# A change to a kernel

A Trainium2 kernel in Tile. Each change is traced through the code before it is run; then its result is given, and at the end why.

## The inputs

From the reference program:

~~~python
D_MODEL = 1024
BATCH = 1
SEQ = 1024
DEPTH = 2
BLOCK_Q = 128
EPS = 1e-6
NEG_INF = -1e30
ROPE_THETA = 10000.0
MLA_HEADS = 8
MLA_Q_RANK = 256
MLA_KV_RANK = 128
MLA_NOPE = 64
MLA_ROPE = 32
MLA_QK = MLA_NOPE + MLA_ROPE
MLA_V = 64
SB_HEADS = 8
SB_DIM = 64
SB_WIDTH = SB_HEADS * SB_DIM
FOX_HEADS = 16
FOX_DIM = 64
FOX_WIDTH = FOX_HEADS * FOX_DIM
D_FF = ((8 * D_MODEL // 3 + 255) // 256) * 256
EVEN_IN = MLA_Q_RANK + MLA_KV_RANK + MLA_ROPE + 3 * SB_WIDTH
EVEN_OUT = MLA_HEADS * MLA_V + SB_WIDTH
ODD_IN = 3 * FOX_WIDTH + FOX_HEADS
ODD_OUT = FOX_WIDTH
kernel_name = 'hybrid_mla_stickbreaking_fox_block'
_drawn_inputs = setup_inputs
def setup_inputs(seed: int = 0) -> dict:
    key = jax.random.key(seed)
    ks = iter(jax.random.split(key, 32))
    def dense(shape):
        return jax.random.normal(next(ks), shape, jnp.float32) * shape[0] ** -0.5
    def gain(n):
        return 1.0 + 0.1 * jax.random.normal(next(ks), (n,), jnp.float32)
    x = jax.random.normal(next(ks), (BATCH, SEQ, D_MODEL), jnp.float32)
    offsets = jax.random.randint(next(ks), (BATCH, 1), 0, SEQ, dtype=jnp.int32)
    positions = (offsets + jnp.arange(SEQ, dtype=jnp.int32)[None, :]).astype(jnp.int32)
    return {
        'x': x,
        'positions': positions,
        'l0_attn_norm': gain(D_MODEL),
        'l0_w_in': dense((D_MODEL, EVEN_IN)),
        'l0_mla_q_a_norm': gain(MLA_Q_RANK),
        'l0_mla_w_q_up': dense((MLA_Q_RANK, MLA_HEADS * MLA_QK)),
        'l0_mla_kv_a_norm': gain(MLA_KV_RANK),
        'l0_mla_w_kv_up': dense((MLA_KV_RANK, MLA_HEADS * (MLA_NOPE + MLA_V))),
        'l0_mla_q_norm': gain(MLA_QK),
        'l0_mla_k_norm': gain(MLA_QK),
        'l0_w_o': dense((EVEN_OUT, D_MODEL)),
        'l0_ffn_norm': gain(D_MODEL),
        'l0_w_gate': dense((D_MODEL, D_FF)),
        'l0_w_up': dense((D_MODEL, D_FF)),
        'l0_w_down': dense((D_FF, D_MODEL)),
        'l1_attn_norm': gain(D_MODEL),
        'l1_w_in': dense((D_MODEL, ODD_IN)),
        'l1_fox_f_bias': 3.0 + 0.5 * jax.random.normal(next(ks), (FOX_HEADS,), jnp.float32),
        'l1_fox_q_norm': gain(FOX_DIM),
        'l1_fox_k_norm': gain(FOX_DIM),
        'l1_w_o': dense((ODD_OUT, D_MODEL)),
        'l1_ffn_norm': gain(D_MODEL),
        'l1_w_gate': dense((D_MODEL, D_FF)),
        'l1_w_up': dense((D_MODEL, D_FF)),
        'l1_w_down': dense((D_FF, D_MODEL)),
    }
def setup_inputs(seed=0):
    import zlib
    import numpy as np
    out = dict(_drawn_inputs(seed))
    spreads = {}
    factors = {'l0_mla_q_a_norm': 5.447,
     'l0_mla_kv_a_norm': 3.097,
     'l0_mla_q_norm': 4.685,
     'l0_mla_k_norm': 4.721,
     'l1_attn_norm': 2.751,
     'l1_fox_q_norm': 5.196,
     'l1_fox_k_norm': 5.103}
    for name, (base, spread) in spreads.items():
        noise = np.random.default_rng([zlib.crc32(name.encode()), seed]).standard_normal(out[name].shape)
        drawn = base * np.exp(spread * noise) if base else spread * noise
        out[name] = __import__('jax').numpy.asarray(drawn.astype(out[name].dtype))
    for name, factor in factors.items():
        out[name] = (out[name] * factor).astype(out[name].dtype)
    return out
~~~

## The kernel

This version passes the check below. Parts that the changes do not touch are left out, as marked.

~~~python
import math
from contextlib import ExitStack
import numpy as np
import concourse.bass as bass
import concourse.tile as tile
from concourse import mybir
F32 = mybir.dt.float32
F32R = mybir.dt.float32r
BF16 = mybir.dt.bfloat16
I32 = mybir.dt.int32
AF = mybir.ActivationFunctionType
ALU = mybir.AluOpType
AX = mybir.AxisListType
PSUM = bass.MemoryType.PSUM
DRAM = bass.MemoryType.DRAM
P = 128
T = 1024
H = 512
EPS = 1e-6
NEG = -1e30
NB = T // P
VW = 65
DOWN = (3, 3, 3, 2)
ORDER = (1, 6, 5, 7, 2, 4, 3)
MU = (62, 2, 2)
BUFS = {"b4": 28, "TA": 3, "TB": 3, "C": 6, "hA": 2, "hB": 2, "r1": 1, "U2": 1, "U3": 1, "rs0": 1, "rs1": 1, "raw": 6, "S": 3, "wo": 5,
        "M": 2, "m8": 2, "mr": 2, "rd": 2, "rr": 2}
BANKS = {"pa": 2, "pb": 2, "pc": 2, "pd": 2}
AR = {"Sm": ("pa", "pb", "pc"), "sm": ("pa", "pb", "pc"), "St": ("pa", "pb", "pc")}
LAG = 12
RLAG = 7
MOFF = 56
PRE = 2
AMD = {(6, 0), (7, 0)}
FGT = 7
LATE = (0,)
PESQ = (0, 16)
EB4 = 3
SQT = "C"
VPRE = 6
GA = {0: (0, 2), 8: (0, 2), 16: (0, 1, 2, 3), 24: (0, 2)}
ROT = {"f": 2, "m": 2}
HK0 = (63, 70, 80)
HK1 = (127, 134, 144)
RINGS = {"T": ("TA", "TB"), "mt": ("S", "TB"), "hl": ("hA", "hB"), "hm": ("hA",), "s": ("hB", "b4"), "m": ("hA", "b4", "hB", "b4"), "f": ("hA", "b4", "hB", "b4"),
         "Ex": ("TA", "TB", "b4"), "Ey": ("TA", "TB", "raw"), "Ez": ("TA", "raw", "TB", "S"), "Eb": ("TA", "b4", "TB", "b4"),
         "ba": ("pa",), "bb": ("pb",), "bc": ("pc",), "pm": ("pd",), "mu": ("pc",), "Ss": ("pa", "pb"),
         **AR}
MAGIC = 12582912.0
PI_A, PI_B, PI_C = 6.28125, 1.9350051879882812e-3, 3.0199159819567529e-7
CST = {}
# ... lines 52 to 56 left out
CSTW = _off
CSTP = CST["ceil"][1]
class Steps:
    def __init__(self, gen, n, each):
        self.gen, self.due, self.each = gen, {}, each
        self.steps = range(0, n)
    def run(self, t):
        if t == self.steps[-1]:
            for _ in self.gen:
                pass
        elif t % self.each == 0:
            next(self.gen, None)
class Heads:
    def __init__(self, k, ph, n, lag, first, second, load, vsrc, oS, hooks={}, keep=False):
        self.hooks, self.keep = hooks, keep
        self.k, self.ph, self.n, self.lag, self.first, self.second, self.load = k, ph, n, lag, first, second, load
        self.vsrc, self.oS = vsrc, oS
        self.st, self.fix, self.due, self.ob = {}, {}, {}, {}
        self.steps = range(-3, n * NB + lag + 8 + 2 * RLAG)
    def later(self, k, f, *args):
        self.due.setdefault(self.step + k, []).append((f, args))
    def run(self, t):
# ... lines 79 to 96 left out
        if 0 <= h < n:
            self.first(st[h], (b + ROT.get(self.ph, 0)) % NB, b)
        if 0 <= g < n:
            self.second(st[g], c)
# ... lines 101 to 104 left out
def drive(*streams):
    at = min(s.steps[0] + o for s, o in streams)
    end = max(s.steps[-1] + o for s, o in streams)
    for t in range(at, end + 1):
        for s, o in streams:
            if t - o in s.steps:
                s.run(t - o)
    assert not any(s.due for s, _ in streams)
class Trunk:
    def __init__(self, tc, I, out):
        self.tc, self.nc, self.I, self.out = tc, tc.nc, I, out
        self.turn = {}
        self.rings = dict(RINGS)
    def tl(self, tag, name, shape=(P, H), dt=F32):
        if tag in self.rings:
            tag = self.ring(tag)
        return self.big.tile(list(shape), dt, name=name, tag=tag, bufs=BUFS[tag])
    def ring(self, name):
        tags = self.rings[name]
        self.turn[name] = n = self.turn.get(name, -1) + 1
        self.last = tags[n % len(tags)]
        return self.last
    def hl(self, name, shape=(P, 2, H), dt=F32R, ring="hl"):
        return self.tl(ring, name, shape, dt)
    def bank(self, name, shape=(P, H), ring="St"):
        return self.ps.tile(list(shape), F32, name=name, tag=self.ring(ring), bufs=BANKS[self.last])
    def split(self, hi, lo, src, sign=1.0):
        nc = self.nc
        if sign == 1.0:
            nc.scalar.activation(hi, src, AF.Copy)
            nc.vector.tensor_tensor(lo, src, hi.bitcast(F32), ALU.subtract)
        else:
            nc.scalar.activation(hi, src, AF.Copy, scale=sign)
            nc.vector.scalar_tensor_tensor(lo, src, sign, hi.bitcast(F32), ALU.mult, ALU.subtract)
    def add(self, o, a, b, pool=False):
        (self.nc.gpsimd if pool else self.nc.vector).tensor_tensor(o, a, b, ALU.add)
    def gadd(self, o, a, b, op):
        return self.nc.gpsimd.tensor_tensor(o, a, b, op)
    def load(self, dst, src):
        return self.nc.sync.dma_start(dst, src)
    def constants(self, es):
        tc, nc, I = self.tc, self.nc, self.I
        cp = self.cp
        c = cp.tile([P, CSTP], F32, name="cst")
        self.load(c, I["cst"][:, 0:CSTP])
        m = self.hl("cstm", (P, CSTW - CSTP), F32)
        self.load(m, I["cst"][:, CSTP:CSTW])
        self.c = lambda n: c[:, CST[n][0]:CST[n][1]]
        def cm(n):
            return m[:, CST[n][0] - CSTP:CST[n][1] - CSTP]
        self.ident = self.c("ident")
        self.identb = cp.tile([P, P], BF16, name="identb")
        nc.vector.tensor_copy(self.identb, self.ident)
        self.ceil = self.c("ceil")
        self.zi = cp.tile([P, H], F32, name="zi")
        nc.vector.memset(self.zi, 0.0)
        nc.vector.tensor_copy(self.zi[:, H - P:H], self.ident)
        self.maskk = cp.tile([P, 2 * P], BF16, name="maskkb")
        nc.vector.tensor_copy(self.maskk, cm("maskk"))
        self.maskq = cp.tile([P, P], BF16, name="maskqb")
        nc.vector.tensor_scalar(self.maskq, self.ceil, 0.0, None, ALU.min)
        self.blk = cp.tile([P, 2, 32], F32R, name="blkr")
        nc.vector.tensor_copy(self.blk, cm("blk").rearrange("p (a b) -> p a b", a=2))
        self.rblk = cp.tile([P, 32], F32R, name="rblkr")
        nc.vector.tensor_copy(self.rblk, cm("rblk"))
        self.kblk = cp.tile([P, 32], F32R, name="kblkr")
        nc.vector.tensor_copy(self.kblk, cm("kblk"))
        self.oner = cp.tile([P, P], F32R, name="oner")
        nc.vector.tensor_scalar(self.oner, self.ident, 0.0, 1.0, ALU.mult, ALU.add)
        self.one = self.oner.bitcast(F32)
        self.eps = cp.tile([P, 1], F32, name="eps")
        nc.vector.memset(self.eps, EPS)
        g = cp.tile([P, I["gains"].shape[1]], F32, name="gains")
        self.load(g, I["gains"])
        self.g = g
        self.gq = cp.tile([P, 3], F32, name="gq")
        nc.vector.tensor_scalar(self.gq[:, 0:2], g[:, 35:37], 96 ** -0.5, None, ALU.mult)
        nc.vector.tensor_scalar(self.gq[:, 2:3], g[:, 39:40], 0.125, None, ALU.mult)
        self.gn = cp.tile([P, 2], F32, name="gn")
        nc.vector.tensor_scalar(self.gn[:, 0:1], self.gq[:, 2:3], -1.0, None, ALU.mult)
        nc.vector.tensor_scalar(self.gn[:, 1:2], g[:, 40:41], -1.0, None, ALU.mult)
        self.half = cp.tile([P, P], F32R, name="halfr")
        nc.vector.tensor_copy(self.half, cm("half"))
        self.dr = es.enter_context(tc.tile_pool(name="dram", bufs=1, space=DRAM))
    def rstd(self, out, ps, n, tag="T"):
        nc = self.nc
        rows = ps.shape[0]
        y = self.tl(tag, "y", ps.shape)
        out = y if out is None else out
        t = self.tl(tag, "t", ps.shape)
        nc.scalar.activation(y, ps, AF.Abs_reciprocal_sqrt, bias=self.eps[0:rows], scale=1.0 / n)
        nc.vector.scalar_tensor_tensor(t, y, -0.5 / n, y, ALU.mult, ALU.mult)
        nc.vector.scalar_tensor_tensor(t, ps, n * EPS, t, ALU.add, ALU.mult)
        nc.vector.scalar_tensor_tensor(out, t, 1.5, y, ALU.add, ALU.mult)
        return out
    def xadds(self, xa, xb):
        X11, X12, X21, X22 = xa[0], xa[1], xb[0], xb[1]
        T1 = self.tl("T", "T1")
        self.gadd(T1, X12, X11, ALU.subtract)
        T2 = self.tl("T", "T2")
        self.gadd(T2, X22, T1, ALU.subtract)
        T3 = X12
        self.gadd(T3, X22, X12, ALU.subtract)
        T4 = self.tl("T", "T4")
        self.gadd(T4, T2, X21, ALU.subtract)
        return (1, X11), (6, T2), (5, T1), (7, T3), (2, X21), (4, T4), (3, X22)
    def xprep(self, X, i, xa, xb):
        self.xsplit(X, i, self.xadds(xa, xb))
    def xsplit(self, X, i, parts):
        for n, s in parts:
            t = self.tl("b4", "xo", (P, 2, H), F32R)
            X[n, i] = t
            self.split(t[:, 0], t[:, 1], s)
    def pair(self, w, nk, X, evac, first=None, acc=None):
        nc = self.nc
        raw = []
        for b in range(4):
            t = self.tl("raw", "raw", (P, 4, P))[:, 0:nk]
            self.load(t, w[:, b])
            raw.append(t)
        A11, A12, A21, A22 = raw
        def s(name):
            return self.tl("S", name, (P, 4, P))[:, 0:nk]
        S1 = s("S1")
        self.gadd(S1, A21, A22, ALU.add)
        S2 = s("S2")
        self.gadd(S2, S1, A11, ALU.subtract)
        S3 = s("S3")
        self.gadd(S3, A11, A21, ALU.subtract)
        S4 = s("S4")
        self.gadd(S4, A12, S2, ALU.subtract)
        A = {}
        src = {1: A11, 6: S2, 5: S1, 7: S3, 2: A12, 4: A22, 3: S4}
        for n in ORDER:
            t = self.tl("hl" if first and n in ORDER[5:] else "wo", "wo", (P, 2, 4, P), F32R)
            self.split(t[:, 0, 0:nk], t[:, 1, 0:nk], src[n], -1.0 if n == 4 else 1.0)
            A[n] = t
        if first or acc is None:
            r1 = self.tl("r1", "r1")
            U2 = self.tl("U2", "U2")
            U3 = self.tl("U3", "U3")
        if first:
            return self.kmajor(A, X, first, evac, r1, U2, U3)
        ba, bb, bc = [self.bank(n, ring=n) for n in ("ba", "bb", "bc")]
        def prod(n, bank, first):
            m = 0
            for k in range(nk):
                for a, b in ((0, 0), (0, 1), (1, 0)):
                    nc.tensor.matmul(bank, A[n][:, a, k], X[n, k][:, b], start=first and m == 0,
                                     stop=m == 3 * nk - 1, skip_group_check=True)
                    m += 1
        if acc is not None:
            r = {}
            def plus(ti, hf, bank):
                if (ti, hf) not in r:
                    r[ti, hf] = acc(ti, hf)
                nc.vector.tensor_tensor(r[ti, hf], bank, r[ti, hf], ALU.add)
            prod(1, ba, True)
            plus(1, 1, ba)
            plus(1, 0, ba)
# ... lines 265 to 268 left out
            plus(1, 1, bc)
            prod(7, bb, False)
            plus(1, 1, bb)
            evac(1, 1, r[1, 1])
            prod(2, ba, False)
            plus(0, 0, ba)
            evac(0, 0, r[0, 0])
            prod(4, bb, False)
            plus(1, 0, bb)
            evac(1, 0, r[1, 0])
            prod(3, bc, False)
            plus(0, 1, bc)
            evac(0, 1, r[0, 1])
            return
        prod(1, ba, True)
        nc.scalar.copy(r1, ba)
        prod(6, bb, True)
        nc.vector.tensor_tensor(U2, bb, r1, ALU.add)
        prod(5, bc, True)
        prod(7, bb, False)
        nc.vector.tensor_tensor(U3, bb, r1, ALU.add)
        prod(2, ba, False)
        evac(0, 0, ba, None)
        evac(1, 1, bc, U3)
        prod(4, bb, False)
        evac(1, 0, bb, r1)
        prod(3, bc, False)
        evac(0, 1, bc, U2)
    def kmajor(self, A, X, ks, evac, r1, U2, U3):
        nc = self.nc
        bank = {n: self.bank(f"P{n}", ring=r) for n, r in
                ((1, "ba"), (6, "bb"), (5, "bc"), (7, "bb"), (2, "ba"), (4, "pm"), (3, "bc"))}
        for m, k in enumerate(ks):
            for n in ORDER:
                for i, (a, b) in enumerate(((0, 0), (0, 1), (1, 0))):
                    nc.tensor.matmul(bank[n], A[n][:, a, k], X[n, k][:, b], start=m == 0 and i == 0,
                                     stop=m == len(ks) - 1 and i == 2, skip_group_check=True)
        nc.scalar.copy(r1, bank[1])
        nc.vector.tensor_tensor(U2, bank[6], r1, ALU.add)
        nc.vector.tensor_tensor(U3, bank[7], U2, ALU.add)
        evac(0, 0, bank[2], r1)
        evac(1, 1, bank[5], U3)
        nc.vector.tensor_tensor(U2, bank[5], U2, ALU.add)
        evac(1, 0, bank[4], U3)
        evac(0, 1, bank[3], U2)
    def emul(self, out, bank, add, m):
        nc = self.nc
        if add is None:
            nc.vector.tensor_tensor(out, bank, m, ALU.mult)
        else:
            nc.vector.tensor_tensor(out, bank, add, ALU.add)
            self.gadd(out, out, m, ALU.mult)
    def spill_hl(self, dst, hf, c, lo_pool=False, swap=False, ring="hl", gain=None):
        nc = self.nc
        t = self.hl("sp", ring=ring)
        hi, lo = (t[:, 1], t[:, 0]) if swap else (t[:, 0], t[:, 1])
        nc.scalar.activation(hi, c, AF.Copy, scale=1.0 if gain is None else gain)
        if gain is not None:
            nc.vector.scalar_tensor_tensor(lo, c, gain, hi.bitcast(F32), ALU.mult, ALU.subtract)
        elif lo_pool:
            self.gadd(lo, c, hi.bitcast(F32), ALU.subtract)
        else:
            nc.vector.tensor_tensor(lo, c, hi.bitcast(F32), ALU.subtract)
        nc.sync.dma_start(dst.rearrange("l p t -> p l t")[:, :, hf * H:(hf + 1) * H], t.bitcast(F32))
    def entry(self, gcol):
        return {"X": {}, "g": gcol, "rs": [self.tl(f"rs{h}", f"rs{h}", dt=F32R if gcol == 16 else F32) for h in range(2)], "n": 0}
    def absorb(self, e, i, x, out=None):
        if e["g"] not in LATE:
            self.squares(e, x, out)
        nc = self.nc
        q = []
        for a, k in enumerate((i, i + 4)):
            row = []
            pr = self.hl("xg2", dt=F32) if out == "hl" else None
            for h in range(2):
                c = x[a][h]
                y = pr[:, h] if out == "hl" else self.tl("C", "xg")
                gain = self.g[:, e["g"] + k:e["g"] + k + 1]
                if 2 * a + h in GA[e["g"]]:
                    nc.scalar.activation(y, c, AF.Copy, scale=gain)
                else:
                    nc.vector.tensor_scalar(y, c, gain, None, ALU.mult)
                row.append(y)
            q.append(row)
        self.xprep(e["X"], i, q[0], q[1])
        if e["g"] in LATE:
            self.squares(e, x, out)
        if i == 3:
            self.norms(e)
    def squares(self, e, x, out):
        nc = self.nc
        for a in range(2):
            for h in range(2):
                first = e["n"] < 2
                pe = e["g"] in PESQ
                sq = e["rs"][h] if first and not pe else self.tl(SQT if out is True else "T", "sq")
                nc.scalar.activation(sq, x[a][h], AF.Square)
                if pe:
                    if e["n"] == 0:
                        e["pm"] = self.bank("pmr", ring="pm")
                    nc.tensor.matmul(e["pm"][64 * h:64 * h + 64], self.one[:, 0:64], sq, start=first, stop=e["n"] > 13,
                                     skip_group_check=True)
                elif not first:
                    self.add(e["rs"][h], e["rs"][h], sq)
                e["n"] += 1
    def eps_rows(self, e):
        nc = self.nc
        for h in range(2):
            v = self.tl("T", "ev", (64, H))
            nc.vector.tensor_scalar(v, e["pm"][64 * h:64 * h + 64], EPS / 1024, EPS * EPS, ALU.mult, ALU.add)
            t = e["rs"][h]
            nc.scalar.copy(t[0:64], v)
            nc.vector.tensor_tensor(t[64:P], v, t[0:64].bitcast(F32), ALU.subtract)
    def from_eps(self, em):
        nc = self.nc
        out = []
        for h in range(2):
            pm = self.bank("pme", ring="pm")
            nc.tensor.matmul(pm, self.oner, em[h], start=True, stop=True)
            n = 64 * EPS
            y = self.tl("T", "ye")
            t = self.tl("T", "te")
            nc.scalar.activation(y, pm, AF.Abs_reciprocal_sqrt, scale=1.0 / n)
            nc.vector.scalar_tensor_tensor(t, y, -0.5 / n, y, ALU.mult, ALU.mult)
            nc.vector.tensor_tensor(t, pm, t, ALU.mult)
            r = self.tl(f"rs{h}", f"rs{h}")
            nc.vector.scalar_tensor_tensor(r, t, 1.5, y, ALU.add, ALU.mult)
            out.append(r)
        return out
    def norms(self, e):
        if e["g"] == 16:
            return self.eps_rows(e)
        if e["g"] in PESQ:
            r = self.rstd(None, e["pm"], 1024)
            for h in range(2):
                for b in range(2):
                    self.nc.scalar.copy(e["rs"][h][64 * b:64 * b + 64], r[64 * h:64 * h + 64])
            return
        for h in range(2):
            t = self.hl("ahl")
            self.split(t[:, 0], t[:, 1], e["rs"][h])
            pm = self.bank("pmr", ring="pm")
            self.ssq_mm(pm, self.oner, t, True, True)
            self.rstd(e["rs"][h], pm, 1024)
    def enter(self, src, gcol):
        e = self.entry(gcol)
        for i in range(4):
            q = []
            for k in (i, i + 4):
                x = self.tl("b4" if i < EB4 else "hl", "x", (P, 2, H))
                for h in range(2):
                    self.load(x[:, h], src[k * P:(k + 1) * P, h * H:(h + 1) * H])
                q.append([x[:, 0], x[:, 1]])
            self.absorb(e, i, q, True)
        return e["X"], e["rs"]
    def sq_hl(self, c):
        nc = self.nc
        sq = self.tl("T", "sqh")
        nc.scalar.activation(sq, c, AF.Square)
        t = self.hl("sqhl")
        nc.vector.tensor_copy(t[:, 0], sq)
        self.gadd(t[:, 1], sq, t[:, 0].bitcast(F32), ALU.subtract)
        return t
    def ssq_mm(self, ps, lhsT, t, start, stop):
        nc = self.nc
        nc.tensor.matmul(ps, lhsT, t[:, 0], start=start, stop=False, skip_group_check=True)
        nc.tensor.matmul(ps, lhsT, t[:, 1], start=False, stop=stop, skip_group_check=True)
    def ssq_full(self, ps, lhsT, c, start, stop, tag="T"):
        sq = self.tl(tag, "sqf")
        self.nc.scalar.activation(sq, c, AF.Square)
        self.nc.tensor.matmul(ps, lhsT.bitcast(F32), sq, start=start, stop=stop, skip_group_check=True)
    def vtile(self, ring):
        t = self.hl("vhl", (P, 4, 2, 2, VW), ring=ring)
        for l in range(2):
            self.nc.gpsimd.memset(t[:, :, :, l, 64:VW].bitcast(F32), 1.0 - l)
        return t
    def v_rows(self, dst, hf, c):
        nc = self.nc
        pm = self.bank("pmv", (P, 4, 2, 64), ring="pm")
        for b in range(4):
            nc.tensor.transpose(pm[:, b].rearrange("p a d -> p (a d)"), c[:, b * P:(b + 1) * P], self.ident)
        t = self.vtile("hl")
        nc.scalar.activation(t[:, :, :, 0, 0:64], pm, AF.Copy)
        nc.vector.tensor_tensor(t[:, :, :, 1, 0:64], pm, t[:, :, :, 0, 0:64].bitcast(F32), ALU.subtract)
        nc.sync.dma_start(dst[:, hf * 4:hf * 4 + 4], t.bitcast(F32))
    def rope_tables(self):
        nc, I, d = self.nc, self.I, self.dr
        pos = d.tile([16, T], I32, name="posr")
# ... lines 457 to 463 left out
        for name, quarter in (("cos", 1), ("sin", 0)):
            k = self.tl("T", f"k{name}", (P, P))
            nc.vector.tensor_scalar(k, ang, 0.5 / math.pi, 0.25 * quarter, ALU.mult, ALU.add)
            nc.vector.tensor_scalar(k, k, MAGIC, None, ALU.add)
            nc.vector.tensor_scalar(k, k, MAGIC, None, ALU.subtract)
            r = self.tl("T", f"r{name}", (P, 2, P))
            r0 = r[:, 0]
# ... lines 471 to 478 left out
            sc = d.tile([2, 16, T], F32, name=f"{name}d")
# ... lines 480 to 482 left out
    def rope_load(self):
        out = []
        for sc, name in zip(self.tabs, ("cos", "sin")):
            t = self.tl("b4", name, (P, T))
            for i in range(4):
                self.load(t[32 * i:32 * i + 32], sc)
            out.append(t)
        self.cos, self.sin = out
    def rotate(self, out, src, hf):
        nc = self.nc
        sl = slice(hf * H, (hf + 1) * H)
        sw = self.tl("mt", "sw")
        nc.vector.stream_shuffle(sw, src, list(range(16, 32)) + list(range(16)))
        self.gadd(sw, sw, self.sin[:, sl], ALU.mult)
        self.gadd(out, src, self.cos[:, sl], ALU.mult)
        self.gadd(out, out, sw, ALU.add)
    def layer0_in(self):
        nc, I, tc = self.nc, self.I, self.tc
        d = self.dr
        self.mq = d.tile([6, 2, P, T], F32, name="mq")
        self.mk = d.tile([6, 2, P, T], F32, name="mk")
        self.sq = d.tile([4, 2, P, T], F32, name="sq")
        self.sk = d.tile([4, 2, P, T], F32, name="sk")
        self.vS = d.tile([8, P, NB, 2, 2, VW], F32, name="vS")
        X, rs = self.enter(I["xT"], 0)
        w = I["w0in"]
        craw = d.tile([2, P, T], F32, name="craw")
        kraw = d.tile([2, P, T], F32, name="kraw")
        def ev_raw(dst):
            def f(ti, hf, bank, add):
                c = self.tl("C", "c")
                self.emul(c, bank, add, rs[hf])
                nc.sync.dma_start(dst[ti, :, hf * H:(hf + 1) * H], c)
            return f
        def ev_hl(dst, j):
            def f(ti, hf, bank, add):
                c = self.tl("C", "c")
                self.emul(c, bank, add, rs[hf])
                self.spill_hl(dst[j + ti], hf, c)
            return f
        def ev_v(j):
            def f(ti, hf, bank, add):
                c = self.tl("C", "c")
                self.emul(c, bank, add, rs[hf])
                self.v_rows(self.vS[j + ti], hf, c)
            return f
        self.pair(w[0], 4, X, ev_raw(craw), first=(0, 1, 2, 3))
        self.rope_tables()
        self.pair(w[1], 4, X, ev_raw(kraw))
        for j in (0, 2):
            self.pair(w[2 + j // 2], 4, X, ev_hl(self.sq, j))
            if j == 0:
                self.latents(craw, kraw)
        for j in (0, 2):
            self.pair(w[4 + j // 2], 4, X, ev_hl(self.sk, j))
        for j in (0, 2):
            self.pair(w[6 + j // 2], 4, X, ev_v(4 + j))
        self.craw, self.kraw = craw, kraw
    def latents(self, craw, kraw):
        nc = self.nc
        self.nS = self.dr.tile([3, 2, P, 2, H], F32, name="nS")
        for i, n, src, gcol in ((0, 2, craw, 32), (2, 1, kraw, 34)):
            for h in range(2):
                ps = self.bank("psn", ring="pm")
                cs = []
                for k in range(n):
                    c = self.tl("C", "cs")
                    self.load(c, src[k, :, h * H:(h + 1) * H])
                    self.ssq_full(ps, self.one, c, k == 0, k == n - 1)
                    cs.append(c)
                r = self.rstd(None, ps, n * P)
                for k in range(n):
                    nc.vector.scalar_tensor_tensor(cs[k], cs[k], self.g[:, gcol + k:gcol + k + 1], r, ALU.mult, ALU.mult)
                    t = self.hl("nhl")
                    self.split(t[:, 0], t[:, 1], cs[k])
                    nc.sync.dma_start(self.nS[i + k, h], t.bitcast(F32))
    def mla_up(self):
        nc, I = self.nc, self.I
# ... lines 561 to 564 left out
        for j in range(3):
            t = self.tl("wo", "wqh", (P, 2, 2, 256), F32R)
            for i in range(2):
                wq = self.tl("mt", "wq", (P, 256))
                self.load(wq, I["wqup"][:, i, j * 256:(j + 1) * 256])
                self.split(t[:, 0, i], t[:, 1, i], wq)
            wqh.append(t)
        for j in range(2):
            t = self.tl("wo", "wkh", (P, 2, H), F32R)
            wk = self.tl("mt", "wk")
            self.load(wk, I["wkvup"][:, j * H:(j + 1) * H])
            self.split(t[:, 0], t[:, 1], wk)
            wkh.append(t)
        yield
        def normed(i, n, h):
            row = []
            for k in range(n):
                t = self.tl("b4", "n", (P, 2, H), F32R)
                self.load(t.bitcast(F32), self.nS[i + k, h])
                row.append(t)
            return row
        def up(wh, rhs):
            ps = self.bank("psu", ring="mu")
            n, m = 3 * len(rhs), 0
            for k, r in enumerate(rhs):
                for a, b in ((0, 0), (0, 1), (1, 0)):
                    nc.tensor.matmul(ps, wh(a, k), r[:, b], start=m == 0, stop=m == n - 1)
                    m += 1
            return ps
        def spread(rr, j):
            pb = self.bank("pb", ring="mu")
            nc.tensor.matmul(pb, sel[:, j], rr, start=True, stop=True)
            return pb
# ... lines 598 to 617 left out
        def place(h, which, g, us, rr):
            dst = self.mq if which == 0 else self.mk
            gq = self.gq if which == 0 else self.g[:, 37:39]
            u = us[0]
            nc.vector.tensor_scalar(u, u, gq[:, 1:2], None, ALU.mult)
            self.rotate(u, u, h)
            for n in (1, 2):
                nc.vector.scalar_tensor_tensor(us[n], us[n], gq[:, 0:1], spread(rr, n), ALU.mult, ALU.mult)
                self.spill_hl(dst[2 * g + n - 1], h, us[n], lo_pool=True, ring="hm")
            nc.vector.tensor_tensor(u, u, spread(rr, 0), ALU.mult)
            self.spill_hl(dst[4 + g], h, u, lo_pool=True, ring="hm")
# ... lines 629 to 666 left out
    def layer1_in(self, e):
        nc, I, tc = self.nc, self.I, self.tc
        d = self.dr
        self.fq = d.tile([8, 2, P, T], F32, name="fq")
        self.fk = d.tile([8, 2, P, T], F32, name="fk")
        self.vF = d.tile([8, P, NB, 2, 2, VW], F32, name="vF")
        X, em = e["X"], e["rs"]
# ... lines 674 to 699 left out
        def ev_v(j):
            def f(ti, hf, bank, add):
                c = self.tl("C", "c")
                self.emul(c, bank, add, rs[hf])
                self.v_rows(self.vF[j + ti], hf, c)
            return f
# ... lines 706 to 716 left out
    def forget(self, X, rs):
        nc, I, d = self.nc, self.I, self.dr
        self.crow = d.tile([2, 16, T], F32, name="crow")
        def ft(name, shape, dt=F32):
            return self.tl("T", name, shape, dt)
        wf = self.tl("T", "wf", (P, 8, 16))
# ... lines 723 to 725 left out
        self.split(wh[:, :, 0:16], wh[:, :, 32:48], wf)
        def mm(ps, n, base, start, stop):
            for k in range(4):
                for b in range(2):
                    nc.tensor.matmul(ps, wh[:, base + k], X[n, k][:, b], start=start and k == 0 and b == 0,
                                     stop=stop and k == 3 and b == 1, skip_group_check=True)
# ... lines 732 to 740 left out
        fz = d.tile([16, T], F32, name="fz")
        flog = d.tile([16, T], F32, name="flog")
# ... lines 743 to 754 left out
        nc.scalar.activation(e, e, AF.Exp, scale=-1.0)
# ... lines 756 to 759 left out
        nc.scalar.activation(u, l, AF.Exp, scale=-1.0)
# ... lines 761 to 764 left out
        last = self.cp.tile([16, 1], F32, name="flast")
        ncr = d.tile([16, T], F32, name="ncr")
# ... lines 767 to 781 left out
        for i in range(2):
            nc.sync.dma_start(self.crow[i].rearrange("h (b t) -> (h b) t", b=NB), hl[:, i].bitcast(F32))
    def operand(self, name, lo, hi):
        t = self.tl("b4", name, (P, T), F32R)
        self.load(t[0:64].bitcast(F32), lo)
        self.load(t[64:P].bitcast(F32), hi)
        return t
    def loadv(self, src, j):
        v = []
        for b in range(0, NB, 3):
            n = min(3, NB - b)
            t = self.tl("b4", "v", (P, 3, 2, 2, VW), F32R)[:, 0:n]
            self.load(t.bitcast(F32), src[j, :, b:b + n])
            v.append(t)
        return v
    def fixed(self, s, name, h, row):
        key = (name, h % 4)
        if key not in s.fix:
            t = self.tl("b4", f"{name}{key[1]}", (P, T), F32R)
            n = P - row
            self.nc.vector.tensor_scalar(t[row:P], self.one[0:n, 0:1].broadcast_to([n, T]), 0.0, None, ALU.mult)
            s.fix[key] = t
            return t, True
        return s.fix[key], False
    def fox_load(self, s, a, part):
        h = a["h"]
# ... lines 808 to 825 left out
    def mla_load(self, s, a, part):
# ... lines 827 to 829 left out
        o = a.setdefault("ops", {})
        for n, src, m in ((("QH", self.mq, 0), ("KH", self.mk, 0)) if part == 0 else
                          (("QL", self.mq, 1), ("KL", self.mk, 1))):
            t, new = self.fixed(s, n, h, 96)
            if new and n == "KH":
                self.load(t[96:97].bitcast(F32), self.rows[2:3])
            self.load(t[0:64].bitcast(F32), src[h // 2, m, r])
            self.load(t[64:96].bitcast(F32), src[4 + h // 4, m, rr])
            o[n] = t
        if part == 0:
# ... lines 840 to 843 left out
    def chunks(self, w):
        for hf in range(1 + (w > H)):
            c0 = hf * H
            c1 = min(c0 + H, w)
            yield hf, c0, c1, min(T, -(-c1 // 256) * 256)
    def scores_max(self, a, i, b):
# ... lines 850 to 853 left out
        M = a["M"]
        lhs, rhs = a["max"]
        for hf, c0, c1, e1 in self.chunks(w):
            S = self.bank("Sm", ring="Sm")
# ... lines 858 to 861 left out
            if diag:
                nc.tensor.matmul(S[:, n - P:n], self.identb, self.maskq, start=False, stop=True, skip_group_check=True)
            m = i + 4 * hf
            nc.vector.tensor_reduce(M[:, m:m + 1], S[:, 0:n], AX.X, ALU.max)
        if b == NB - 1:
# ... lines 867 to 869 left out
            mr = self.tl("mr", "mr", (NB, P), F32R)
            nc.scalar.copy(mr, pt)
            nc.scalar.dma_start(a["mrow"].bitcast(F32), mr.bitcast(F32))
    def softmax_block(self, a, j):
        nc = self.nc
        q0 = j * P
        for hf in range(q0 // H, 2):
# ... lines 877 to 880 left out
            S = self.bank("St", ring="St")
# ... lines 882 to 886 left out
            if diag:
                w = q0 + P - s
                nc.tensor.matmul(S[:, o:o + w], self.identb, self.maskk[:, 2 * P - w:2 * P], start=False, stop=True,
                                 skip_group_check=True)
            E = self.tl("T", "E")
# ... lines 892 to 894 left out
            nc.scalar.activation(ph[:, o:H], S[:, o:H], AF.Exp)
            nc.vector.tensor_tensor(pl[:, o:H], E[:, o:H], ph[:, o:H].bitcast(F32), ALU.subtract)
            a["s"].later(2, self.pv, a, j, hf, o, ph, pl)
    def pv(self, a, j, hf, o, ph, pl):
        nc = self.nc
        if j == 0 and hf == 0:
            a["O"] = [self.bank(f"O{h}", ring="pm") for h in range(2)]
        v = a["v"][j // 3][:, j % 3, a["vi"]]
        last = j == 4 * hf + 3
        for m, (l, p) in enumerate(((0, ph), (1, ph), (0, pl))):
            nc.tensor.matmul(a["O"][hf][0:VW, o:H], v[:, l], p[:, o:H], start=j == 0 and m == 0,
                             stop=last and m == 2, skip_group_check=True)
        if last:
            self.finish(a, hf)
    def finish(self, a, hf):
# ... lines 910 to 913 left out
        if a["s"].ph == "s":
            nc.scalar.copy(o[r:r + 64], O[0:64])
            if a["vi"] == 1:
                nc.sync.dma_start(a["oS"][:, cols], o)
            return
        if hf == 0:
            a["dn"] = self.tl("b4", "dn", (P, T))
        nc.scalar.copy(a["dn"][64:65, cols], O[64:65])
        nc.vector.tensor_copy(o[r:r + 64], O[0:64])
        if hf == 0:
            return
        if a["vi"] == 0:
            a["s"].rd = self.dr.tile([2, T], F32, name="rd", tag="rd", bufs=2)
# ... lines 927 to 931 left out
    def invert(self, a, rc):
        nc = self.nc
        self.tc.keep_in_program_order(nc.vector.reciprocal(rc, rc))
        rr = self.dr.tile([2, T], F32, name="rr", tag="rr", bufs=2)
        nc.gpsimd.dma_start(rr.rearrange("a (p k) -> p a k", k=NB), rc)
        rb = self.tl("b4", "rb", (P, T))
        for i in range(2):
            nc.gpsimd.dma_start(rb[64 * i:64 * i + 64], rr[i].unsqueeze(0).broadcast_to([64, T]))
        a["s"].later(RLAG, self.scale, a, rb)
    def scale(self, a, rb):
        nc = self.nc
        for hf in range(2):
            o = a["o"][hf]
            self.gadd(o, o, rb[:, hf * H:(hf + 1) * H], ALU.mult)
            if a["s"].keep and a["h"] == a["s"].n - 1:
                continue
            nc.gpsimd.dma_start(a["oS"][:, hf * H:(hf + 1) * H], o)
    def stick_load(self, s, a, part):
        if part:
            return
        h = a["h"]
        r = slice((h % 2) * 64, (h % 2) * 64 + 64)
        q, k = self.sq[h // 2], self.sk[h // 2]
        a.update(QA=self.operand("QA", q[0, r], q[1, r]),
                 KA=self.operand("KA", k[0, r], k[0, r]),
                 KB=self.operand("KB", k[1, r], k[1, r]), A={}, At={})
    def atile(self, a, i):
        n, o = {7: (0, 0), 6: (1, 0), 0: (1, 7), 5: (2, 0), 1: (2, 6), 4: (3, 0), 2: (3, 5), 3: (4, 0)}[i]
        if n not in a["At"]:
            a["At"][n] = self.tl("b4", f"A{n}", (P, T))
        a["A"][i] = a["At"][n][:, o * P:(o + i + 1) * P]
        return a["A"][i]
    def stick_block(self, a, i, b):
# ... lines 965 to 967 left out
        A = self.atile(a, i)
        om = {}
        for hf, c0, c1, e1 in self.chunks(w):
            S = self.bank("Sz", ring="Ss")
            for t, n in ((a["KA"], 0), (a["KB"], 1)):
                nc.tensor.matmul(S[:, 0:e1 - c0], a["QA"][:, i * P:(i + 1) * P], t[:, c0:e1], start=n == 0,
                                 stop=n == 1, skip_group_check=True)
            nc.scalar.activation(A[:, c0:c1], S[:, 0:c1 - c0], AF.Sigmoid, scale=0.125)
            om[hf] = self.tl("TA", "om")
            nc.scalar.activation(om[hf][:, 0:c1 - c0], S[:, 0:c1 - c0], AF.Sigmoid, scale=-0.125)
        up = None
        for hf, c0, c1, e1 in reversed(list(self.chunks(w))):
            R = self.tl("C", "R")
# ... lines 981 to 990 left out
    def stick_out(self, a, j):
        nc = self.nc
        for hf in range(j // 4, 2):
            S = self.bank("Sa", ring="Ss")
# ... lines 995 to 1000 left out
            ph, pl = t[:, 0], t[:, 1]
            self.split(ph[:, o:H], pl[:, o:H], S[:, o:H])
            a["s"].later(1, self.pv, a, j, hf, o, ph, pl)
    def out_x(self, X, oS, i, last=None):
        q = []
        for k in (2 * i, 2 * i + 1):
            if last is not None and k % 2:
                q.append(last)
                continue
            x = self.tl("b4", "o2", (P, T))
            self.load(x, oS[k])
            q.append((x[:, 0:H], x[:, H:T]))
        self.xprep(X, i, q[0], q[1])
    def out_proj(self, w, X, res, dst, e, order):
        nc = self.nc
        for p in range(4):
            got = {}
            def place(ti, hf):
                return slice((p + 4 * ti) * P, (p + 4 * ti + 1) * P), slice(hf * H, (hf + 1) * H)
            def start(ti, hf):
                if ti not in got:
                    got[ti] = self.hl("res", dt=F32)
                r = got[ti][:, hf]
                self.load(r, res[place(ti, hf)])
                return r
            def done(ti, hf, r):
                nc.sync.dma_start(dst[place(ti, hf)], r)
                got[ti, hf] = r
            def f(ti, hf, bank, add):
                r = start(ti, hf)
                if add is not None:
                    self.gadd(r, r, add, ALU.add)
                nc.vector.tensor_tensor(r, bank, r, ALU.add)
                done(ti, hf, r)
            if p == 0:
                self.pair(w[p], 4, X, f, first=order)
            else:
                self.pair(w[p], 4, X, done, acc=start)
            self.absorb(e, p, [[got[t, h] for h in range(2)] for t in range(2)])
    def ffn(self, l, e, src, dst, nxt):
        nc, I = self.nc, self.I
        hS = self.dr.tile([22, P, T], F32, name=f"hS{l}")
        X, rs = e["X"], e["rs"]
        wg, wu = I[f"w{l}g"], I[f"w{l}u"]
        early = []
        def hadds(i):
            q = []
            for k in (2 * i, 2 * i + 1):
                t = self.hl("hld", dt=F32)
                self.load(t.rearrange("p a b -> p (a b)"), hS[k])
                q.append((t[:, 0], t[:, 1]))
            return self.xadds(*q)
        for i in range(11):
            s2 = {}
            def fg(ti, hf, bank, add):
                c = self.tl("C", "s")
                self.emul(c, bank, add, rs[hf])
                nc.scalar.activation(c, c, AF.Silu)
                self.gadd(c, c, rs[hf], ALU.mult)
                s2[ti, hf] = c
            def fu(ti, hf, bank, add):
                s = s2[ti, hf]
                if add is None:
                    nc.vector.tensor_tensor(s, bank, s, ALU.mult)
                else:
                    u = self.tl("T", "u")
                    nc.vector.tensor_tensor(u, bank, add, ALU.add)
                    self.gadd(s, s, u, ALU.mult)
                nc.sync.dma_start(hS[2 * i + ti, :, hf * H:(hf + 1) * H], s)
            self.pair(wg[i], 4, X, fg, first=i == 0 and (0, 1, 2, 3))
            if i == 10:
                for k in range(PRE):
                    early.append(hadds(k))
            self.pair(wu[i], 4, X, fu)
        acc = {}
        base = 0
        for c, nk in enumerate(DOWN):
            X = {}
            for i in range(nk):
                self.xsplit(X, i, early.pop(0) if early else hadds(base + i))
            end = c == len(DOWN) - 1
            for p in range(4):
                got = {}
                def place(ti, hf):
                    return slice((p + 4 * ti) * P, (p + 4 * ti + 1) * P), slice(hf * H, (hf + 1) * H)
                def start(ti, hf):
                    key = (p, ti, hf)
                    if c == 0:
                        if p == 0 or (p == 1 and ti == 0):
                            acc[key] = self.tl("C", "acc")
                        else:
                            if (p, ti, 1 - hf) not in acc:
                                acc[p, ti] = self.tl("b4", "acc2", (P, 2, H))
                            acc[key] = acc[p, ti][:, hf]
                        self.load(acc[key], src[place(ti, hf)])
                    return acc[key]
                def done(ti, hf, r):
                    if end:
                        nc.sync.dma_start(dst[place(ti, hf)], r)
                        got[ti, hf] = r
                def f(ti, hf, bank, add):
                    r = start(ti, hf)
                    if add is not None:
                        self.gadd(r, r, add, ALU.add)
                    nc.vector.tensor_tensor(r, bank, r, ALU.add)
                    done(ti, hf, r)
                if p == 0:
                    self.pair(I[f"w{l}d{c}"][p], nk, X, f, first=tuple(range(nk)))
                else:
                    self.pair(I[f"w{l}d{c}"][p], nk, X, done, acc=start)
                if end and nxt is not None:
                    self.absorb(nxt, p, [[got[t, h] for h in range(2)] for t in range(2)], "hl")
            base += nk
    def run(self):
        tc, nc, I = self.tc, self.nc, self.I
        with ExitStack() as es:
            self.cp = es.enter_context(tc.tile_pool(name="const", bufs=1))
            self.big = es.enter_context(tc.tile_pool(name="big", bufs=1))
            self.ps = es.enter_context(tc.tile_pool(name="psum", bufs=1, space=PSUM))
            self.constants(es)
            d = self.dr
            self.rows = d.tile([4, T], F32, name="rows")
            nc.sync.dma_start(self.rows, I["rows"])
            oS = d.tile([8, P, T], F32, name="oS0")
            x1 = d.tile([T, T], F32, name="x1")
            x2 = d.tile([T, T], F32, name="x2")
            x3 = d.tile([T, T], F32, name="x3")
            oS1 = d.tile([8, P, T], F32, name="oS1")
            self.layer0_in()
            X = {}
            m = Heads(self, "m", 8, LAG, self.scores_max, self.softmax_block, self.mla_load, self.vS, oS, {
                HK0[0]: lambda: self.out_x(X, oS, 2), HK0[1]: lambda: self.out_x(X, oS, 3), HK0[2]: lambda: self.out_x(X, oS, 0)},
                True)
            drive((Steps(self.mla_up(), MU[0], MU[1]), MU[2]),
# ... lines 1135 to 1142 left out
            X = {}
# ... lines 1144 to 1151 left out
def _pairs(W, tiles, kt1, kt2):
    ks1 = np.concatenate([np.arange(k * P, (k + 1) * P) for k in kt1])
    ks2 = np.concatenate([np.arange(k * P, (k + 1) * P) for k in kt2])
    out = np.empty((len(tiles), P, 4, len(kt1), P), W.dtype)
    for i, (c1, c2) in enumerate(tiles):
        for b, (c, ks) in enumerate(((c1, ks1), (c1, ks2), (c2, ks1), (c2, ks2))):
            out[i, :, b] = W[ks][:, c].reshape(len(kt1), P, P).transpose(1, 0, 2)
    return out
def _cols(start):
    return np.arange(start, start + P)
def _constants():
    c = np.zeros((P, CSTW), np.float32)
    def put(n, a):
        c[:, CST[n][0]:CST[n][1]] = a.reshape(P, -1)
# ... lines 1166 to 1178 left out
def layouts(a):
    W = {k: np.asarray(v) for k, v in a.items()}
    o = {"xT": np.ascontiguousarray(W["x"][0].T), "positions": W["positions"], "cst": _constants(),
         "rows": np.repeat(np.array([[1.0], [1.0], [-1.0], [0.0]], np.float32), T, 1)}
    lo, hi = [0, 1, 2, 3], [4, 5, 6, 7]
    kr = np.tile(np.arange(384, 416), 4)
    tiles = [(_cols(0), _cols(128)), (_cols(256), kr)]
    tiles += [(_cols(416 + 256 * i), _cols(416 + 256 * i + 128)) for i in range(6)]
    o["w0in"] = _pairs(W["l0_w_in"], tiles, lo, hi)
    nope = np.concatenate([np.arange(96 * h, 96 * h + 64) for h in range(8)])
    rope = np.concatenate([np.arange(96 * h + 64, 96 * h + 96) for h in range(8)])
# ... lines 1190 to 1192 left out
    o["wkvup"] = np.ascontiguousarray(W["l0_mla_w_kv_up"][:, np.concatenate([kn, kn + 64])])
    o["w1in"] = _pairs(W["l1_w_in"], [(_cols(256 * i), _cols(256 * i + 128)) for i in range(12)], lo, hi)
    o["w1f"] = np.ascontiguousarray(W["l1_w_in"][:, 3072:3088].reshape(8, P, 16).transpose(1, 0, 2))
    out_tiles = [(_cols(P * p), _cols(P * (p + 4))) for p in range(4)]
    for l in range(2):
        o[f"w{l}o"] = _pairs(W[f"l{l}_w_o"], out_tiles, [0, 2, 4, 6], [1, 3, 5, 7])
        ff = [(_cols(256 * i), _cols(256 * i + 128)) for i in range(11)]
        o[f"w{l}g"] = _pairs(W[f"l{l}_w_gate"], ff, lo, hi)
        o[f"w{l}u"] = _pairs(W[f"l{l}_w_up"], ff, lo, hi)
        b = 0
        for c, nk in enumerate(DOWN):
            o[f"w{l}d{c}"] = _pairs(W[f"l{l}_w_down"], out_tiles, [2 * (b + i) for i in range(nk)],
                                    [2 * (b + i) + 1 for i in range(nk)])
            b += nk
    g = np.zeros((P, 42), np.float32)
    def tall(n):
        return W[n].reshape(-1, P).T
# ... lines 1210 to 1212 left out
    for c, n in ((35, "l0_mla_q_norm"), (37, "l0_mla_k_norm")):
        g[:, c] = np.tile(W[n][:64], 2)
        g[:, c + 1] = np.tile(W[n][64:], 4)
    g[:, 39], g[:, 40] = np.tile(W["l1_fox_q_norm"], 2), np.tile(W["l1_fox_k_norm"], 2)
# ... lines 1217 to 1225 left out
def kernel(**inputs):
    import concourse.bacc as _bacc
    from concourse.bass_utils import run_bass_kernel_spmd as _run
    nc = _bacc.Bacc("TRN2", target_bir_lowering=False, num_devices=1)
    arrays, I = {}, {}
    for name, a in layouts(inputs).items():
        arrays[f"in_{name}_dram"] = a
        I[name] = nc.dram_tensor(f"in_{name}_dram", a.shape, mybir.dt.from_np(a.dtype), kind="ExternalInput").ap()
    out = nc.dram_tensor("out_0_dram", (T, T), F32, kind="ExternalOutput").ap()
# ... lines 1235 to 1239 left out
~~~

## The check

Each version is built for the chip and then run in the instruction-level simulator with its race detector on. The run must end, and the outputs must be finite and agree with the reference within bounds. A version can fail by a data race, a semaphore race, a deadlock, NaN or inf, wrong values, a read of memory that it has not written, or a refusal by the build. The simulator fills memory that was never written with NaN and refuses most reads of bytes that still belong to an earlier tile. Tile gives a tile its slot at its first write; tiles of one tag take their slots in the order in which the code first writes them, while other ready work may be reordered; a deadlock over slots is found when the kernel is built.

## Change 1, to the kernel above

~~~diff
--- before.py
+++ after.py
@@ -128,8 +128,17 @@
         return self.tl(ring, name, shape, dt)
     def bank(self, name, shape=(P, H), ring="St"):
         return self.ps.tile(list(shape), F32, name=name, tag=self.ring(ring), bufs=BANKS[self.last])
-    def split(self, hi, lo, src, sign=1.0):
-        nc = self.nc
+    def split(self, hi, lo, src, sign=1.0, ps=False):
+        nc = self.nc
+        if ps:
+            nc.scalar.activation(hi, src, AF.Copy, scale=sign)
+            b = self.bank("hp", tuple(src.shape), ring="pm")
+            nc.scalar.copy(b, hi.bitcast(F32))
+            if sign == 1.0:
+                nc.vector.tensor_tensor(lo, src, b, ALU.subtract)
+            else:
+                nc.vector.scalar_tensor_tensor(lo, src, sign, b, ALU.mult, ALU.subtract)
+            return
         if sign == 1.0:
             nc.scalar.activation(hi, src, AF.Copy)
             nc.vector.tensor_tensor(lo, src, hi.bitcast(F32), ALU.subtract)
@@ -208,14 +217,14 @@
         T4 = self.tl("T", "T4")
         self.gadd(T4, T2, X21, ALU.subtract)
         return (1, X11), (6, T2), (5, T1), (7, T3), (2, X21), (4, T4), (3, X22)
-    def xprep(self, X, i, xa, xb):
-        self.xsplit(X, i, self.xadds(xa, xb))
-    def xsplit(self, X, i, parts):
+    def xprep(self, X, i, xa, xb, ps=False):
+        self.xsplit(X, i, self.xadds(xa, xb), ps)
+    def xsplit(self, X, i, parts, ps=False):
         for n, s in parts:
             t = self.tl("b4", "xo", (P, 2, H), F32R)
             X[n, i] = t
-            self.split(t[:, 0], t[:, 1], s)
-    def pair(self, w, nk, X, evac, first=None, acc=None):
+            self.split(t[:, 0], t[:, 1], s, ps=ps)
+    def pair(self, w, nk, X, evac, first=None, acc=None, ps=False):
         nc = self.nc
         raw = []
         for b in range(4):
@@ -237,7 +246,7 @@
         src = {1: A11, 6: S2, 5: S1, 7: S3, 2: A12, 4: A22, 3: S4}
         for n in ORDER:
             t = self.tl("hl" if first and n in ORDER[5:] else "wo", "wo", (P, 2, 4, P), F32R)
-            self.split(t[:, 0, 0:nk], t[:, 1, 0:nk], src[n], -1.0 if n == 4 else 1.0)
+            self.split(t[:, 0, 0:nk], t[:, 1, 0:nk], src[n], -1.0 if n == 4 else 1.0, ps)
             A[n] = t
         if first or acc is None:
             r1 = self.tl("r1", "r1")
@@ -332,7 +341,7 @@
         nc.sync.dma_start(dst.rearrange("l p t -> p l t")[:, :, hf * H:(hf + 1) * H], t.bitcast(F32))
     def entry(self, gcol):
         return {"X": {}, "g": gcol, "rs": [self.tl(f"rs{h}", f"rs{h}", dt=F32R if gcol == 16 else F32) for h in range(2)], "n": 0}
-    def absorb(self, e, i, x, out=None):
+    def absorb(self, e, i, x, out=None, ps=False):
         if e["g"] not in LATE:
             self.squares(e, x, out)
         nc = self.nc
@@ -350,7 +359,7 @@
                     nc.vector.tensor_scalar(y, c, gain, None, ALU.mult)
                 row.append(y)
             q.append(row)
-        self.xprep(e["X"], i, q[0], q[1])
+        self.xprep(e["X"], i, q[0], q[1], ps)
         if e["g"] in LATE:
             self.squares(e, x, out)
         if i == 3:
@@ -1035,8 +1044,8 @@
             if p == 0:
                 self.pair(w[p], 4, X, f, first=order)
             else:
-                self.pair(w[p], 4, X, done, acc=start)
-            self.absorb(e, p, [[got[t, h] for h in range(2)] for t in range(2)])
+                self.pair(w[p], 4, X, done, acc=start, ps=True)
+            self.absorb(e, p, [[got[t, h] for h in range(2)] for t in range(2)], ps=True)
     def ffn(self, l, e, src, dst, nxt):
         nc, I = self.nc, self.I
         hS = self.dr.tile([22, P, T], F32, name=f"hS{l}")
@@ -1107,7 +1116,7 @@
                 if p == 0:
                     self.pair(I[f"w{l}d{c}"][p], nk, X, f, first=tuple(range(nk)))
                 else:
-                    self.pair(I[f"w{l}d{c}"][p], nk, X, done, acc=start)
+                    self.pair(I[f"w{l}d{c}"][p], nk, X, done, acc=start, ps=True)
                 if end and nxt is not None:
                     self.absorb(nxt, p, [[got[t, h] for h in range(2)] for t in range(2)], "hl")
             base += nk
~~~

### Trace

1. Hunks in order.
 - `split` gains `ps`. With it, ACT writes `hi`, a tile `b = self.bank("hp", ..., ring="pm")` of tag `pd` (2 slots) gets `nc.scalar.copy(b, hi.bitcast(F32))`, and VectorE forms `lo` from `src` and `b`.
 - `xprep`, `xsplit` pass `ps` on; each of the 7 parts then takes a `b4` tile and a `pd` tile.
 - `pair` passes `ps` to its 7 weight splits (tags `wo` and `pd`).
 - `absorb` passes `ps` to `xprep`.
 - `out_proj`: `ps=True` for pairs p = 1, 2, 3 and for `absorb` at every p.
 - `ffn`: `ps=True` for the down pairs with p = 1, 2, 3; `absorb(nxt, ...)` keeps the default.

2. Operands and shapes. `src` in `pair` is `(P, nk, P)`: nk = 4 gives 512 fp32, 2048 bytes, one bank; nk = 3 and 2 give 1536 and 1024 bytes. In `absorb` it is `(P, H)`, again 2048 bytes. The PSUM write is fp32 by ScalarE, which the Trainium skill's PSUM page allows. VectorE reads `src` from SBUF and `b` from PSUM: one PSUM tensor input, within that page's limit of one. `b` is fully written by the copy before the subtract, and its bytes equal `hi`, so `lo` is the same number as before. GpSimd does not touch `b`. Values and legality raise nothing.

3. Sign. For n == 4, `scale=sign` makes hi = round(-src), and `lo = src * sign - b` matches the old branch. With sign 1.0 the extra `scale=1.0` changes nothing.

4. Does `pd` clash with a held bank in `ffn`? With `nxt` at gcol 16, `squares` opens `e["pm"]` at `e["n"] == 0` (p = 0) and holds it until `stop=e["n"] > 13` and `eps_rows` at p = 3. Pairs p = 1..3 then put 7 `hp` tiles each through the one remaining slot. Each `hp` lives from the ACT copy to the VectorE subtract, neither needing a later `pd` tile. Slots come from a free pool: `s.fix` tiles already sit in `b4` for many heads while other `b4` tiles turn over. One free slot therefore suffices; slower, not stuck.

5. `wo` has 5 slots for 7 weight tiles, so the 6th `hi` (n = 4) waits for the release of n = 1's tile by `prod(1, ba, True)`. Its `hp` is first written only after that. Within one pair the earlier `hp` tiles are already done by then, and `prod(1)` needs no `pd` tile that follows. This closes within the pair.

6. Now `out_proj`, where both users appear. The code order of `pd` first writes is:
 - p = 0: `P4` in `kmajor` (ring "pm");
 - `absorb(e, 0)`: 7 `hp`, one per `xo` part;
 - pair p = 1: 7 `hp` for weights;
 - `absorb(e, 1)`: 7; pair p = 2: 7; `absorb(e, 2)`: 7; pair p = 3: 7; `absorb(e, 3)`: 7.
 Tiles of one tag are first written in that order, so no weight `hp` of p = 1 may be written before all 7 of `absorb(e, 0)`.

7. What does the first `hp` of `absorb(e, 0)` need? `xsplit` does `t = self.tl("b4", "xo", (P, 2, H), F32R)`; `split` writes `hi = t[:, 0]` and then copies `hi` into `b`. The write of `hi` needs a `b4` slot.

8. How many `b4` slots are free then? `BUFS["b4"]` is 28. The input X of `out_proj` comes from `out_x`, i = 0..3, each through `xprep` and `xsplit`, each making 7 `b4` tiles: 28 tiles. The `HK0` hooks show i = 2, 3, 0 for layer 0; the call for the remaining one is in left-out lines of `run`, but pair p = 1 reads `X[n, k]` for `k in range(nk)` with nk = 4 and all seven n, so all 28 must exist. The whole tag is full.

9. When does one of those 28 come free? `X[n, k]` is read by `kmajor` at p = 0 and by `prod(n, ...)` at p = 1, 2 and 3, since the same X is passed to all four. A tile's release depends on all its accessors, so the earliest release is after p = 3's `prod(1, ba, True)`, which frees `X[1, 0..3]`. How did the version before manage? There, `absorb(e, 0)`'s `xo` writes simply waited in tag `b4`, while pairs p = 1, 2 and 3 went ahead: their splits touched only `raw`, `S` and `wo`, and their banks `pa`, `pb`, `pc`. The gains of `absorb(e, 0)` fit in the 6 `C` slots (4 `xg`), releasing its `res` tiles for p = 2. So p = 3's `prod(1)` could run and open `b4`.

10. Does that escape still exist? Pair p = 1's `prod(1)` reads `A[1][:, 1, k]`, the `lo` half (the (a, b) = (1, 0) term). `lo` is now `tensor_tensor(lo, src, b, ALU.subtract)`, which needs `b`, a `pd` tile of pair p = 1. By step 6 this comes after the 7 `hp` of `absorb(e, 0)`. Those need `xo` slots (step 7), which need p = 3's `prod(1)` (step 9). That in turn needs pair p = 3's `lo`, whose `hp` comes after those of p = 1. The chain is:
 - `hp` of `absorb(e, 0)` waits for a `b4` slot;
 - the `b4` slot waits for `prod(1)` of p = 3;
 - `prod(1)` of p = 3 waits for its `hp`;
 - that `hp` waits, by tag order, for `hp` of `absorb(e, 0)`.
 A cycle.

11. Can a free `pd` slot break it? Both `pd` slots may be empty after `P4` is evacuated; the obstacle is the order of first writes, not the number of slots. Can the `hp` write precede `hi`? No: `nc.scalar.copy(b, hi.bitcast(F32))` reads `hi`. Could other `b4` holders let go? All 28 slots belong to X once `kmajor` has its operands, and X needs three more passes. Nor does it matter that `e` is an argument: every `absorb` calls `self.xprep(e["X"], i, q[0], q[1], ps)`.

12. Remaining places, briefly. In `norms` for gcol 8 or 24, `pmr` is a fresh `pd` tile after the last `hp`, harmless in itself. `enter` and the hooks of `Heads` keep `ps=False`, so `O0`/`O1` are untouched while heads run. In `ffn`, the chunk's `xsplit` and `absorb(nxt, ...)` do not use `hp`, so weight `hp` tiles there are not ordered behind blocked `xo` writes.

13. Weighing. Values, operand rules and bank sizes hold; Tile tracks the accesses, so no race shows. The cycle of step 10 does not depend on timing: 28 live tiles in 28 slots, and tag order on `pd`. It should be met first at `out_proj` of layer 0, while the kernel is scheduled at build time. The forecast is a deadlock over slots found by the build.

Verdict before the run: it deadlocks (chance of passing: 5 in 100).

### Result

The version deadlocked.

~~~text
DeadlockException: Deadlock detected!
Tile raw_6956 (needed by I-6957, InstDMACopy from kernel.py::153) is waiting for a slot of tag 'raw' (without tag= or offset=, a tile's tag is its name) of pool 'big' (bufs=6); all of that tag's slots are held by raw_6731, raw_6733, raw_6737, raw_6950, raw_6952, raw_6954.
Tile S4_6745 (needed by I-6746, InstTensorTensor from kernel.py::151) is waiting for a slot of tag 'S' of pool 'big' (bufs=3); all of that tag's slots are held by S1_6739, S2_6741, S3_6743.
Tile wo_6772 (needed by I-6773, InstActivation from kernel.py::134) is waiting for a slot of tag 'wo' (without tag= or offset=, a tile's tag is its name) of pool 'big' (bufs=5); all of that tag's slots are held by wo_6747, wo_6752, wo_6757, wo_6762, wo_6767.
Tile xo_6696 (needed by I-6697, InstActivation from kernel.py::134) is waiting for a slot of tag 'b4' of pool 'big' (bufs=28); all of that tag's slots are held by xo_6152, xo_6155, xo_6158, xo_6161, xo_6164, xo_6167, xo_6170, xo_6326, xo_6329, xo_6332, xo_6335, xo_6338, xo_6341, xo_6344, xo_6459, xo_6462, xo_6465, xo_6468, xo_6471, xo_6474, xo_6477, xo_6497, xo_6500, xo_6503, xo_6506, xo_6509, xo_6512, xo_6515.
Tile res_7235 (needed by I-7236, InstDMACopy from kernel.py::153) is waiting for a slot of tag 'hB' of pool 'big' (bufs=2); all of that tag's slots are held by res_6797, res_7016.
Tile res_7240 (needed by I-7241, InstDMACopy from kernel.py::153) is waiting for a slot of tag 'hA' of pool 'big' (bufs=2); all of that tag's slots are held by res_6802, res_7021.
If the tiles on a line above must be live at the same time, raise bufs= for their tag or give some of them another tag.
  line 1244, in kernel: with tile.TileContext(nc, schedule_with_timeline_sim=True) as tc:
~~~

## Trying a fix

The absorbs before the last pair must use no `pd` tile; the one at p = 3 may.

~~~diff
--- before.py
+++ after.py
@@ -1046,5 +1046,5 @@
             else:
                 self.pair(w[p], 4, X, done, acc=start, ps=True)
-            self.absorb(e, p, [[got[t, h] for h in range(2)] for t in range(2)], ps=True)
+            self.absorb(e, p, [[got[t, h] for h in range(2)] for t in range(2)], ps=p == 3)
     def ffn(self, l, e, src, dst, nxt):
         nc, I = self.nc, self.I
~~~

The 21 weight `hp` tiles now follow only `P4` and each other, so `prod(1)` of p = 3 can run and release `b4` slots. The last absorb's seven `hp` tiles follow every weight `hp`, and no product waits for them. The remaining risk is layer 0's down projection, where `e["pm"]` keeps one `pd` slot while 21 `hp` tiles use the other; each is short-lived, so it should pass. Chance of passing: 85 in 100.

The patched version passed the check.

The run confirms that the patched `absorb` line cures the slot cycle; nothing ran on a chip. It gives up PSUM copies for 21 of 28 `xo` splits per `out_proj`. Two claims are false. Not "unread for want of `lo`" for wo_6747, wo_6752 and wo_6757: the first two matmuls of `prod(1)`, `prod(6)` and `prod(5)` read their `hi`. Not "no product waits for them": products in `ffn` do. Nor "must": by the code, dropping `ps` from pairs 1 to 3 of `out_proj` instead would also do, untested.

## Why change 1 failed

The rule that decides comes from the check's text: tiles of one tag are first written in code order, even when slots of that tag are free. Before the change the weight splits took no `pd` tile, so an `xo` write blocked on `b4` held back nothing that `prod(1)` of p = 3 needed, and it ran and released `b4` slots.

On a chip. The build stops while the instructions are being ordered, so no program exists and nothing reaches a chip.

The trace in hindsight. The trace's forecast was right. Steps 6 to 10 decided it, and the `b4` holders in the message confirm the count of 28.

Step 8 inferred the fourth `out_x` call, which lies in left-out lines of `run`; the 28 `xo` holders settle it. Step 4's question, weight `hp` tiles beside a held `e["pm"]` in `ffn`, is settled by the patched version, which keeps `ps=True` on the down pairs and passes.

To carry over. When a helper called from two places gains a tile of a shared tag, check whether the caller that comes earlier in the code can be blocked on another tag while the later one must run to unblock it; first writes in code order then tie the two into a cycle.
